# A change to a kernel

A Trainium2 kernel in Tile. Each change is traced through the code before it is run; then its result is given, and at the end why.

## The inputs

From the reference program:

~~~python
D_MODEL = 1024
BATCH = 1
SEQ = 256
DEPTH = 2
MEM_LEN = 256
MLA_HEADS = 8
MLA_NOPE = 64
MLA_ROPE = 32
MLA_V = 64
MLA_Q_RANK = 384
MLA_KV_RANK = 256
ROPE_BASE = 10000.0
NSA_HEADS = 8
NSA_KV_HEADS = 2
NSA_GROUP = NSA_HEADS // NSA_KV_HEADS
NSA_DH = 64
CMP_STRIDE = 16
CMP_BLOCK = 2 * CMP_STRIDE
CMP_HIDDEN = 128
SEL_BLOCK = 64
N_SEL = 16
WINDOW = 512
FORCED_SCORE = 1e4
XA_HEADS = 4
XA_DH = D_MODEL // XA_HEADS
D_FF = 2816
CONV_W = 3
QB = 128
DEEPNORM_ALPHA = (2.0 * DEPTH) ** 0.25
DEEPNORM_BETA = (8.0 * DEPTH) ** -0.25
LN_EPS = 1e-5
RMS_EPS = 1e-6
NEG = -1e30
IN_SPLITS = (
    MLA_Q_RANK,
    MLA_KV_RANK,
    MLA_ROPE,
    NSA_HEADS * NSA_DH,
    NSA_KV_HEADS * NSA_DH,
    NSA_KV_HEADS * NSA_DH,
    NSA_KV_HEADS * NSA_DH,
    NSA_KV_HEADS * NSA_DH,
    NSA_KV_HEADS * NSA_DH,
    NSA_KV_HEADS * NSA_DH,
    NSA_HEADS * 3,
)
IN_COLS = sum(IN_SPLITS)
MIX_WIDTH = MLA_HEADS * MLA_V + NSA_HEADS * NSA_DH
~~~

The reference program's inputs, by name, type and shape:

~~~text
x: float32 [1, 256, 1024]
mem: float32 [1, 256, 1024]
ln_in_g: float32 [1024]
ln_in_b: float32 [1024]
ln_mem_g: float32 [1024]
ln_mem_b: float32 [1024]
w_in: float32 [2, 1024, 1976]
mla_cq_g: float32 [2, 384]
mla_w_uq: float32 [2, 384, 768]
mla_ckv_g: float32 [2, 256]
mla_w_ukv: float32 [2, 256, 1024]
nsa_pe_k: float32 [2, 32, 64]
nsa_w1_k: float32 [2, 2048, 128]
nsa_b1_k: float32 [2, 128]
nsa_w2_k: float32 [2, 128, 64]
nsa_pe_v: float32 [2, 32, 64]
nsa_w1_v: float32 [2, 2048, 128]
nsa_b1_v: float32 [2, 128]
nsa_w2_v: float32 [2, 128, 64]
w_out: float32 [2, 1024, 1024]
ln1_g: float32 [2, 1024]
ln1_b: float32 [2, 1024]
xa_wq: float32 [2, 1024, 1024]
xa_wkv: float32 [2, 1024, 2048]
xa_wo: float32 [2, 1024, 1024]
ln2_g: float32 [2, 1024]
ln2_b: float32 [2, 1024]
ffn_w_up: float32 [2, 1024, 5632]
ffn_conv_w: float32 [2, 3, 5632]
ffn_conv_b: float32 [2, 5632]
ffn_w_down: float32 [2, 2816, 1024]
ln3_g: float32 [2, 1024]
ln3_b: float32 [2, 1024]
~~~

## The kernel

This version passes the check below. Parts that the changes do not touch are left out, as marked.

~~~python
import math
from contextlib import ExitStack
import numpy as np
import concourse.bass as bass
import concourse.tile as tile
from concourse import mybir
from concourse._compat import with_exitstack
F32 = mybir.dt.float32
F32R = mybir.dt.float32r
BF16 = mybir.dt.bfloat16
AF = mybir.ActivationFunctionType
ALU = mybir.AluOpType
AX = mybir.AxisListType
PSUM = bass.MemoryType.PSUM
P = 128
D = 1024
S = 256
DEPTH = 2
NT = S // P
KD = D // P
QR = 384
KVR = 256
NOPE = 64
ROPE = 32
HM = 8
HN = 8
DH = 64
XH = 4
DFF = 2816
NF = DFF // P
NC = 15
ALPHA = (2.0 * DEPTH) ** 0.25
LN_EPS = 1e-5
RMS_EPS = 1e-6
BIG = 1e30
C_CQ, C_CKV, C_NQ, C_KC, C_KS, C_VS, C_KW, C_VW = 0, 384, 672, 1184, 1440, 1568, 1696, 1824
PAR = {}
# ... lines 38 to 44 left out
NPAR = _n
def consts():
    f = np.float32
    ident = np.eye(P, dtype=f)
    q = np.arange(P)[:, None]
    k = np.arange(S)[None, :]
    dist = (P + q - k).astype(f)
    neg = np.where(dist >= 0, -dist, -BIG).astype(f)
    tri = np.where(dist >= 0, 0.0, -BIG).astype(f)
    inv = (np.float32(10000.0) ** (-np.arange(0, ROPE, 2, dtype=f) / np.float32(ROPE))).astype(f)
    ang = np.arange(S, dtype=f)[:, None] * inv[None, :]
    cos, sin = np.cos(ang).astype(f), np.sin(ang).astype(f)
    cs = np.ones((P, S), f)
    cs[64:80], cs[80:96] = cos.T, cos.T
    cs[96:112], cs[112:128] = -sin.T, sin.T
    kcs = np.concatenate([cos, cos, -sin, sin], 1).reshape(NT, P, 64).transpose(1, 0, 2)
    slopes = (2.0 ** (-8.0 * np.arange(1, HN + 1) / HN)).astype(f)
    t = np.arange(S).reshape(NT, P).T[:, :, None, None]
    cend = (np.arange(16) * 16 + 31)[None, None, None, :]
    ok = (cend <= t) & (np.arange(16) < NC)
    ok = np.broadcast_to(ok, (P, NT, HN, 16))
    ctab = np.where(ok, -(slopes * 8.0)[None, None, :, None] * (t - cend), -BIG).astype(f)
    return {
        "c_ident": ident, "c_neg": neg, "c_tri": tri, "c_cs": cs, "c_kcs": np.ascontiguousarray(kcs),
        "c_ctab": np.ascontiguousarray(ctab), "c_cok": np.ascontiguousarray(ok.astype(f)),
    }
CFG = [
    {'attn': 'kc nq1 nq0 par k cmp v mem tab qk0 cq qk1 cps ckv cmt fill av0 qk2 av1 av2 ch qk3 kr mq2 mq0 fill mkv par2 mq1 mq3 av3 mqk2 mqk3 mqk0 mqk1 mav0 mav1 fill mav3 mav2', 'cross': 'q2 q3 q0 q1 qk2 qk3 qk0 v0 v2 v1 qk1 av2 av0 v3 av1 av3', 'ev': [[[0, 0], [1, 0]], [1, 1]], 'fill': 2, 'lnfill': 3, 'vord': (1, 0, 3, 2), 'xt': ('q1', 'k1', 'q0'), 'opt': {'B': 0, 'M': 1, 'C': 0, 'N00': 0, 'N01': 0, 'N10': 0, 'N11': 0, 'N20': 0, 'N21': 0, 'R0': 1, 'R1': 1, 'K': 0, 'H': 0, 'X0': 0, 'X1': 1}, 'lnact': {'in': [0, 1], 'mem': [1, 0], '1': [1, 1], '2': [0, 0], '3': [0, 1]}, 'last': 5, 'natural': 0, 'bank': {'acc0': 'a', 'acc1': 'a', 'fill': 'a', 'proj': 'a', 'pv': 'a', 'mpv': 'b', 'mlav': 'b', 'xpv': 'b', 'nat': 'a', 'lnt': 'b', 'par': 'a', 'projt': 'a', 'cmp': 'b', 'cmps': 'b', 'cmpt': 'a', 'pt': 'b', 'qk': 'b', 'cht': 'a', 'mla': 'a', 'mqk': 'b', 'xq': 'a', 'xqk': 'a', 'xpt': 'b', 'up': 'b'}},
    {'attn': 'kc nq1 nq0 k cmp v qk0 cps ckv cmt av0 qk1 qk2 cq av1 ch av2 qk3 kr mq0 mkv mq3 mq1 av3 mqk0 mq2 mqk1 mqk3 mav0 mav3 mqk2 mav1 mav2', 'cross': 'q0 q1 q2 q3 qk0 v0 v2 av0 v1 qk1 qk2 qk3 v3 av2 av3 av1', 'ev': [[[0, 0], [0, 0]], [1, 1]], 'fill': 2, 'lnfill': 2, 'vord': (0, 1, 2, 3), 'xt': ('q1', 'k1', 'q0'), 'opt': {'B': 0, 'M': 1, 'C': 0, 'N00': 0, 'N01': 0, 'N10': 0, 'N11': 0, 'N20': 0, 'N21': 0, 'R0': 0, 'R1': 0, 'K': 0, 'H': 0, 'X0': 1, 'X1': 1}, 'lnact': {'in': [1, 1], 'mem': [1, 1], '1': [1, 1], '2': [0, 0], '3': [0, 0]}, 'last': 5, 'natural': 1, 'bank': {'acc0': 'a', 'acc1': 'a', 'fill': 'a', 'proj': 'a', 'pv': 'a', 'mpv': 'b', 'mlav': 'b', 'xpv': 'a', 'nat': 'a', 'lnt': 'b', 'par': 'b', 'projt': 'a', 'cmp': 'b', 'cmps': 'b', 'cmpt': 'a', 'pt': 'b', 'qk': 'b', 'cht': 'a', 'mla': 'a', 'mqk': 'a', 'xq': 'b', 'xqk': 'b', 'xpt': 'b', 'up': 'b'}},
]
SIZES = (4, 6, 6)
BUFS = {"a": 4, "b": 4}
@with_exitstack
def trunk(ctx: ExitStack, tc: tile.TileContext, a: dict, out: bass.AP):
    nc = tc.nc
    V, A, G, T = nc.vector, nc.scalar, nc.gpsimd, nc.tensor
    const = ctx.enter_context(tc.tile_pool(name="const", bufs=1))
    wp = ctx.enter_context(tc.tile_pool(name="wp", bufs=1))
    big = ctx.enter_context(tc.tile_pool(name="big", bufs=1))
    tmp = ctx.enter_context(tc.tile_pool(name="tmp", bufs=2))
    st = ctx.enter_context(tc.tile_pool(name="st", bufs=4))
    ps_ = ctx.enter_context(tc.tile_pool(name="ps", bufs=2, space=PSUM))
    cfg = dict(CFG[0])
    def bank(kind):
        tag = cfg['bank'][kind]
        return ps_.tile([P, 512], F32, name=kind, tag=tag, bufs=BUFS[tag])
    def loadc(name, shape, dtype=F32):
        t = const.tile(shape, dtype, name=name, tag=name)
        nc.sync.dma_start(t, a[name])
        return t
    def bcast(vec, n):
        return bass.AP(tensor=vec.tensor, offset=vec.offset, ap=[[0, P], [1, n]])
    RAW, HL, PP = SIZES
    def piece(nk, n, segs, wn=None, cols=None):
        r = wp.tile([P, 1024], F32, name="raw", tag="raw", bufs=RAW)
        rv = r[:, :nk * n].rearrange("p (k n) -> p k n", k=nk)
        for krange, crange, src, *pr in segs:
            p0, p1 = pr[0] if pr else (0, P)
            nc.sync.dma_start(rv[p0:p1, krange[0]:krange[1], crange[0]:crange[1]], src)
        wn = wn or n
        h = wp.tile([P, 1024], F32R, name="hi", tag="hi", bufs=HL)
        lo = wp.tile([P, 1024], F32R, name="lo", tag="lo", bufs=HL)
        hv = h[:, :nk * wn].rearrange("p (k n) -> p k n", k=nk)
        lv = lo[:, :nk * wn].rearrange("p (k n) -> p k n", k=nk)
        for rs, ds in cols or [(lambda v: v, lambda v: v)]:
            x_, h_, l_ = rs(rv), ds(hv), ds(lv)
            A.activation(h_, x_, AF.Copy)
            V.tensor_tensor(l_, x_, h_.bitcast(F32), op=ALU.subtract)
        return hv, lv
    def wmat(w, cuts, ks=KD, cols=None, wn=None):
        n = sum(c1 - c0 for c0, c1 in cuts)
        per = max(1, 1024 // (wn or n))
        out_ = []
        for k0 in range(0, ks, per):
# ... lines 119 to 125 left out
            out_ += [(h[:, i], lo[:, i]) for i in range(k1 - k0)]
        return out_
    def scale_by(o, x, c, act):
        if act:
            A.activation(o, x, AF.Copy, scale=c)
        else:
            V.tensor_scalar(o, x, c, None, op0=ALU.mult)
    def copy_(o, x, act):
        if act:
            A.activation(o, x, AF.Copy)
        else:
            V.tensor_copy(o, x)
    def split(hl, x):
        A.activation(hl[0], x, AF.Copy)
        V.tensor_tensor(hl[1], x, hl[0].bitcast(F32), op=ALU.subtract)
    def mm_nat(o, xh_, xl_, t, ws):
        for k, (h, lo) in enumerate(ws):
            T.matmul(o, xh_[:, t, k], h, start=k == 0, stop=False)
            T.matmul(o, xh_[:, t, k], lo, start=False, stop=False)
            T.matmul(o, xl_[:, t, k], h, start=False, stop=k == len(ws) - 1)
    def mm_tr(o, xh_, xl_, ws, m0):
        ms = slice(m0, m0 + P)
        for k, (h, lo) in enumerate(ws):
            T.matmul(o, h[:, ms], xh_[:, :, k], start=k == 0, stop=False)
            T.matmul(o, h[:, ms], xl_[:, :, k], start=False, stop=False)
            T.matmul(o, lo[:, ms], xh_[:, :, k], start=False, stop=k == len(ws) - 1)
    xn = [big.tile([P, D], F32, name=f"x{t}", tag=f"x{t}") for t in range(NT)]
    nc.sync.dma_start(xn[0], a["x"][0, 0:P, :])
    def load_gb(g, b, tags=("vmla", "k0")):
        ts_ = []
        for v, tag in zip((g, b), tags):
            t = big.tile([P, D], F32, name="gb" + tag, tag=tag)
            nc.sync.dma_start(t, bcast(v, D))
            ts_.append(t)
        return ts_
    nc.sync.dma_start(xn[1], a["x"][0, P:2 * P, :])
    rows = big.tile([1, 2, D], F32, name="rows", tag="oTh")
    for i, v in enumerate(("ln_in_g", "ln_in_b")):
        nc.scalar.dma_start(rows[:, i], a[v].rearrange("(o d) -> o d", o=1))
    ident = loadc("c_ident", [P, P])
    ones = big.tile([P, 512], F32R, name="ones", tag="q0")
    V.memset(ones.bitcast(F32), 1.0)
    def warm(n, cols):
        pw = bank("lnt")
        for i in range(n):
            T.matmul(pw[:, 0:cols], ones[:, 0:P], ones[:, 0:cols], start=i == 0, stop=i == n - 1)
    mhalf = const.tile([P, 1], F32, name="mhalf", tag="mhalf")
    V.memset(mhalf, -0.5)
    def rsqrt(o, x):
        G.tensor_tensor(o, x, mhalf, op=ALU.pow)
    def layer_norm(y, gb, accs=None, act=False):
        mv = st.tile([P, 6], F32, name="mv", tag="mv")
        s6 = None if act else st.tile([P, 2, 6], F32, name="s6", tag="s6")
# ... lines 179 to 185 left out
        if act:
            jk = tmp.tile([P, D], BF16, name="jkn", tag="hs", bufs=1)
            if accs is None:
                A.activation(jk, y, AF.Copy, accum_out=mv[:, 0:1])
                V.tensor_scalar(mv[:, 4:5], mv[:, 0:1], -1.0 / D, None, op0=ALU.mult)
            else:
                V.tensor_scalar(mv[:, 4:5], mv[:, 0:1], mv[:, 1:2], -1.0 / D, op0=ALU.add, op1=ALU.mult)
            A.activation(jk, y, AF.Square, bias=mv[:, 4:5], accum_out=mv[:, 5:6])
            V.tensor_scalar(mv[:, 2:3], mv[:, 5:6], 1.0 / D, LN_EPS, op0=ALU.mult, op1=ALU.add)
            mu, sub = mv[:, 4:5], ALU.add
        else:
            V.bn_aggr(mv[:, 0:2], s6)
            V.tensor_scalar(mv[:, 2:3], mv[:, 1:2], LN_EPS, None, op0=ALU.add)
            mu, sub = mv[:, 0:1], ALU.subtract
        rsqrt(mv[:, 3:4], mv[:, 2:3])
        for c in range(2):
            sl = slice(c * 512, (c + 1) * 512)
            g_, b_ = [v[c] if isinstance(v, list) else v[:, sl] for v in gb]
            V.scalar_tensor_tensor(y[:, sl], y[:, sl], mu, g_, op0=sub, op1=ALU.mult)
            V.scalar_tensor_tensor(y[:, sl], y[:, sl], mv[:, 3:4], b_, op0=ALU.mult, op1=ALU.add)
    def transposed(x, t, xh, xl):
        for c in range(2):
            pt = bank("lnt")
            for i in range(4):
                k = 4 * c + i
                T.transpose(pt[:, i * P:(i + 1) * P], x[:, k * P:(k + 1) * P], ident)
            pv = pt.rearrange("p (k n) -> p k n", k=4)
            h = xh[:, t, 4 * c:4 * c + 4]
            A.activation(h, pv, AF.Copy)
            V.tensor_tensor(xl[:, t, 4 * c:4 * c + 4], pv, h.bitcast(F32), op=ALU.subtract)
    def new_xT():
        return [big.tile([P, NT, KD, P], F32R, name="xT" + s, tag="xT" + s) for s in "hl"]
    warm(8, 256)
    gb = []
    for i in range(2):
        gb.append([bank("fill") for _ in range(2)])
        for c in range(2):
            T.matmul(gb[i][c], ones[0:1, 0:P].bitcast(F32), rows[:, i, c * 512:(c + 1) * 512], start=True, stop=True)
    xh, xl = new_xT()
    for t in range(NT):
# ... lines 226 to 230 left out
    par = const.tile([P, NPAR], F32, name="par", tag="par")
    def load_params(tiles):
        src = {
            "cw": a["ffn_conv_w"].rearrange("l c (f p) -> (l c f) p", p=P),
            "cb": a["ffn_conv_b"].rearrange("l (f p) -> (l f) p", p=P),
            "b1k": a["nsa_b1_k"],
            "b1v": a["nsa_b1_v"],
            "cqg": a["mla_cq_g"].rearrange("l (f p) -> (l f) p", p=P),
            "ckvg": a["mla_ckv_g"].rearrange("l (f p) -> (l f) p", p=P),
            "pek": a["nsa_pe_k"].rearrange("l (i q) d -> (l i) (q d)", q=2),
            "pev": a["nsa_pe_v"].rearrange("l (i q) d -> (l i) (q d)", q=2),
        }
        for tl in tiles:
            prow = tmp.tile([P, P], F32, name="prow", tag="pT", bufs=4)
            m = 0
            for name, (r0, n) in PAR.items():
                i0, i1 = max(r0, tl * P), min(r0 + n * DEPTH, tl * P + P)
                if i0 < i1:
                    nc.sync.dma_start(prow[i0 - tl * P:i1 - tl * P, :], src[name][i0 - r0:i1 - r0, :])
                    m = i1 - tl * P
            pt = bank("par")
            T.transpose(pt[:, :m], prow[:m, :], ident[:m, :m])
            V.tensor_copy(par[:, tl * P:tl * P + m], pt[:, :m])
    def pcol(name, l, i, n=1):
        r0, r = PAR[name]
        c = r0 + l * r + i
        return par[:, c:c + n]
    tri = const.tile([P, S], F32, name="c_tri", tag="c_tri")
    cs = const.tile([P, S], F32, name="c_cs", tag="c_cs")
    kcs = const.tile([P, NT, 64], F32, name="c_kcs", tag="c_kcs")
    ctab = const.tile([P, NT, HN, 16], F32, name="c_ctab", tag="c_ctab")
    cok = const.tile([P, NT, HN, 16], F32, name="c_cok", tag="c_cok")
    alibi = const.tile([P, HN, S], BF16, name="alibi", tag="alibi")
    def load_tables():
        neg = tmp.tile([P, S], F32, name="neg", tag="pT", bufs=4)
        nc.sync.dma_start(neg, a["c_neg"])
        for h in range(HN):
            G.tensor_scalar(alibi[:, h, :], neg, float(8.0 * 2.0 ** (-(h + 1))), None, op0=ALU.mult)
        nc.sync.dma_start(tri, a["c_tri"])
        nc.sync.dma_start(cs, a["c_cs"])
        nc.sync.dma_start(kcs, a["c_kcs"])
        nc.sync.dma_start(ctab, a["c_ctab"])
        nc.sync.dma_start(cok, a["c_cok"])
    mh, ml = [big.tile([P, NT, KD, P], F32R, name="mT" + s, tag="mT" + s) for s in "hl"]
    def mem_norm():
        mb = big.tile([P, NT, D], F32, name="mb", tag="xkl")
        mg = big.tile([P, 2, D], F32, name="mg", tag="xkh")
        mn, mgb = [mb[:, t] for t in range(NT)], [mg[:, i] for i in range(2)]
        for i, v in enumerate(("ln_mem_g", "ln_mem_b")):
            nc.sync.dma_start(mgb[i], bcast(a[v], D))
        for t in range(NT):
            nc.sync.dma_start(mn[t], a["mem"][0, t * P:(t + 1) * P, :])
        for t in range(NT):
            layer_norm(mn[t], mgb, act=cfg['lnact']['mem'][t])
            transposed(mn[t], t, mh, ml)
    class KV:
        pass
    def kv_work(l):
        kv = KV()
        kv.k = [big.tile([P, KD, S], F32R, name="xk" + s, tag="xk" + s) for s in "hl"]
        kv.v = big.tile([P, NT, D], F32, name="xv", tag="xv")
        w = a["xa_wkv"][l]
        def kpart(i):
            ws = wmat(w, [(i * 256, (i + 1) * 256)])
            pa = bank("fill")
            for m in range(2):
                mm_tr(pa[:, m * S:(m + 1) * S], mh, ml, ws, m * P)
            split([k[:, 2 * i:2 * i + 2, :] for k in kv.k], pa.rearrange("p (m n) -> p m n", m=2))
        def vpart(i, hl=None):
            ws = wmat(w, [(D + i * 256, D + (i + 1) * 256)])
            pa = bank("fill")
            for t in range(NT):
                mm_nat(pa[:, t * S:(t + 1) * S], mh, ml, t, ws)
            src = pa.rearrange("p (t n) -> p t n", t=NT)
            if hl is None:
                A.activation(kv.v[:, :, i * 256:(i + 1) * 256], src, AF.Copy)
            else:
                split(hl, src)
        kv.work = [lambda i=i: kpart(i) for i in range(4)]
        kv.vwork = {i: lambda *hl, i=i: vpart(i, *hl) for i in CFG[l]['vord']}
        return kv
    kvs = {}
    def fill(kv, n):
        for _ in range(n):
            if kv.work:
                kv.work.pop(0)()
            elif kv.vwork:
                kv.vwork.pop(next(iter(kv.vwork)))()
    def residual_ln(accs, t, gb, kind):
        layer_norm(xn[t], gb, [accs[t, c] for c in range(2)], act=cfg['lnact'][kind][t])
    def proj(wsf, xTh, xTl):
        accs = {}
        for c in range(2):
            ws = wsf(c)
            for t in range(NT):
                pa = accs[t, c] = bank(f"acc{t}")
                mm_nat(pa, xTh, xTl, t, ws)
        return accs
    for l in range(DEPTH):
        cfg.update(CFG[l])
        w = a["w_in"][l]
        qs = [big.tile([P, 4, S], F32R, name=f"qs{g}", tag=f"q{g}") for g in range(2)]
        kk = [big.tile([P, 2, 2, S], F32R, name=f"kk{g}", tag=f"k{g}") for g in range(2)]
        kc = st.tile([P, 2, 2, 16], F32R, name="kc", tag="kc", bufs=1)
        vsl = big.tile([P, NT, P], F32, name="vsl", tag="vsl")
        vwn = big.tile([P, NT, P], F32, name="vwn", tag="vwn")
        gates = st.tile([P, NT, 24], F32, name="gates", tag="gates", bufs=1)
        kr = st.tile([P, NT, P], F32, name="kr", tag="kr", bufs=1)
        cqn = big.tile([P, NT, 640], F32, name="cqn", tag="vmla")
        def rms(pa, t, n, o):
            jk = tmp.tile([P, 384], F32, name="jk", tag="pT", bufs=4)
            ss = st.tile([P, 4], F32, name="ss", tag="ss")
            A.activation(jk[:, :n], pa[:, :n], AF.Square, accum_out=ss[:, 0:1])
            V.tensor_scalar(ss[:, 1:2], ss[:, 0:1], 1.0 / n, RMS_EPS, op0=ALU.mult, op1=ALU.add)
            rsqrt(ss[:, 2:3], ss[:, 1:2])
            scale_by(cqn[:, t, o:o + n], pa[:, :n], ss[:, 2:3], cfg['opt'][f'R{o > 0:d}'])
        def in_cq():
            ws = wmat(w, [(0, 384)])
            for t in range(NT):
                pa = bank("proj")
                mm_nat(pa[:, :384], xh, xl, t, ws)
                rms(pa, t, QR, 0)
        def in_ckv():
            ws = wmat(w, [(384, 672)])
            for t in range(NT):
# ... lines 356 to 359 left out
                m1 = st.tile([P, 64], F32, name="m1", tag="m1", bufs=2)
# ... lines 361 to 366 left out
        def in_v():
            ws = wmat(w, [(1568, 1696), (1824, 1976)])
            for t in range(NT):
                pa = bank("proj")
                mm_nat(pa[:, :280], xh, xl, t, ws)
                A.activation(vsl[:, t, :], pa[:, 0:128], AF.Copy)
                A.activation(vwn[:, t, :], pa[:, 128:256], AF.Copy)
                A.activation(gates[:, t, :], pa[:, 256:280], AF.Exp, scale=-1.0)
            V.tensor_scalar(gates, gates, 1.0, None, op0=ALU.add)
            V.reciprocal(gates, gates)
        def in_nq(i):
# ... lines 378 to 386 left out
            for g in range(2):
                a0, b0 = (0, 64) if g == 0 else (64, 0)
                hi = qs[g][a0:a0 + 64, 2 * i:2 * i + 2, :]
                A.activation(hi, pv[a0:a0 + 64], AF.Copy)
                V.tensor_tensor(qs[g][b0:b0 + 64, 2 * i:2 * i + 2, :], pv[a0:a0 + 64], hi.bitcast(F32),
                                op=ALU.subtract)
        def in_k():
# ... lines 394 to 398 left out
            for g in range(2):
                a0 = 64 * g
                src = pv[a0:a0 + 64]
                hi = kk[g][a0:a0 + 64, 0]
                A.activation(hi, src, AF.Copy)
                A.activation(kk[g][64 - a0:128 - a0, 0], src, AF.Copy)
                V.tensor_tensor(kk[g][a0:a0 + 64, 1], src, hi.bitcast(F32), op=ALU.subtract)
                G.memset(kk[g][64 - a0:128 - a0, 1].bitcast(F32), 0.0)
        def in_kc():
# ... lines 408 to 415 left out
            for j, nm in ((0, "pek"), (1, "pev")):
                ch, cl = [tmp.tile([P, 272], F32R, name="c2" + s_, tag="pp", bufs=PP) for s_ in "hl"]
                pv = pbs[j].rearrange("p (i q) -> p q i", q=2)
                for g in range(2):
                    for q in range(2):
                        o_ = ch[64 * q:64 * q + 64, g * P:(g + 1) * P]
                        src = pv[64 * g:64 * g + 64, q, :]
                        A.activation(o_, src, AF.Copy)
                        V.tensor_tensor(cl[64 * q:64 * q + 64, g * P:(g + 1) * P], src, o_.bitcast(F32),
                                        op=ALU.subtract)
                c2.append((ch, cl))
            return c2
        def compress(c2):
            hid = bank("cmp")
            for j, s_ in enumerate("kv"):
# ... lines 431 to 435 left out
                for i0 in range(0, 8, 4):
                    h, lo = piece(4, 256, [((0, 4), (s * P, (s + 1) * P), w1[s, :, i0:i0 + 4]) for s in range(2)])
                    for i in range(i0, i0 + 4):
                        o = hid[0:34, j * 256:(j + 1) * 256]
                        c_h, c_l = ch[:, i:i + 265:8], cl[:, i:i + 265:8]
                        T.matmul(o, c_h, h[:, i - i0], start=i == 0, stop=False)
                        T.matmul(o, c_h, lo[:, i - i0], start=False, stop=False)
                        T.matmul(o, c_l, h[:, i - i0], start=False, stop=i == 7)
            hs = tmp.tile([34, 512], F32, name="hs", tag="hs", bufs=1)
            copy_(hs, hid[0:34, :], cfg['opt']['H'])
            pt = bank("cmp")
            for i in range(4):
                T.transpose(pt[:, i * 34:(i + 1) * 34], hs[:, i * P:(i + 1) * P], ident[0:34, 0:34])
            ht = st.tile([P, 2, 2, 34], F32, name="ht", tag="ht", bufs=1)
            A.activation(ht.rearrange("p a b c -> p (a b c)"), pt[:, 0:136], AF.Copy)
            u = st.tile([P, 2, 2, 15], F32, name="u", tag="cu", bufs=1)
            for j, s_ in enumerate("kv"):
                bs = st.tile([P, 1], F32, name="bs", tag="bs")
                V.scalar_tensor_tensor(bs, ht[:, j, 0, 32:33], pcol("b1" + s_, l, 0), ht[:, j, 1, 33:34],
                                       op0=ALU.add, op1=ALU.add)
                V.scalar_tensor_tensor(u[:, j], ht[:, j, 0, 0:32].rearrange("p (g c) -> p g c", g=2)[:, :, 0:15], bs,
                                       ht[:, j, 1, 0:32].rearrange("p (g c) -> p g c", g=2)[:, :, 1:16],
                                       op0=ALU.add, op1=ALU.add)
            uf = u.rearrange("p j g b -> p (j g b)")
            u2 = st.tile([P, 2, 2, 15], F32, name="u2", tag="cu2", bufs=1)
            u2f = u2.rearrange("p j g b -> p (j g b)")
            V.tensor_tensor(u2f, uf, uf, op=ALU.mult)
            V.tensor_scalar(u2f, u2f, 0.044715, 1.0, op0=ALU.mult, op1=ALU.add)
            V.tensor_tensor(u2f, u2f, uf, op=ALU.mult)
            A.activation(u2f, u2f, AF.Tanh, scale=math.sqrt(2.0 / math.pi))
            gk = st.tile([P, 2, 15], F32, name="gek", tag="gek", bufs=1)
            V.scalar_tensor_tensor(gk, u2[:, 0], 1.0, u[:, 0], op0=ALU.add, op1=ALU.mult)
            gv = st.tile([P, 2, 4, 32], F32, name="gev", tag="gev", bufs=1)
            G.memset(gv, 0.0)
            for g in range(2):
                four = lambda v: v[:, 1, g, None, :].to_broadcast([P, 4, NC])
                V.scalar_tensor_tensor(gv[:, g, :, 0:NC], four(u2), 1.0, four(u), op0=ALU.add, op1=ALU.mult)
            w2 = tmp.tile([P, 3, 64], F32, name="w2", tag="w2", bufs=1)
            for i, s_ in enumerate("kkv"):
                nc.sync.dma_start(w2[:, i, :], a["nsa_w2_" + s_][l])
            pc = bank("cmp")
            T.matmul(pc[:, 0:30], w2[:, 0:2, :], gk, start=True, stop=True)
            for g in range(2):
                T.matmul(pc[:, 128 + g * 64:192 + g * 64], gv[:, g].rearrange("p i b -> p (i b)"), w2[:, 2, :],
                         start=True, stop=True)
            pv = pc[:, :30].rearrange("p (g b) -> p g b", g=2)
            V.memset(kc.bitcast(F32), 0.0)
            V.tensor_scalar(kc[:, :, 0, 0:NC], pv, 0.5, None, op0=ALU.mult)
            V.scalar_tensor_tensor(kc[:, :, 1, 0:NC], pv, 0.5, kc[:, :, 0, 0:NC].bitcast(F32),
                                   op0=ALU.mult, op1=ALU.subtract)
            vct = st.tile([P, 2, 64], F32, name="vct", tag="vct", bufs=1)
            V.tensor_scalar(vct, pc[:, 128:256].rearrange("p (g d) -> p g d", g=2), 0.5, None, op0=ALU.mult)
            return vct
        def put_o(po, kt, n=1):
            hi = oh[:, :, kt:kt + n]
            src = po[:, 0:n * S].rearrange("p (j t n) -> p t j n", j=n, t=NT)
            A.activation(hi, src, AF.Copy)
            V.tensor_tensor(ol[:, :, kt:kt + n], src, hi.bitcast(F32), op=ALU.subtract)
        def probs(heads, scale, shape, mult):
            sm = st.tile(shape, F32, name="sm", tag="sm", bufs=8)
            out_ = []
            for parts, tables, sc, kind in heads:
                p = tmp.tile([P, 384], F32, name="p", tag="pp", bufs=PP)
                nm = st.tile([P, 2], F32, name="nm", tag="nm", bufs=8)
                pc = [p[:, 0:128], p[:, 128:384]]
                scs = [sc(sm, i) for i in range(2)]
                for i, ps in enumerate(parts):
                    V.tensor_tensor_reduce(out=pc[i], in0=ps, in1=tables[i], op0=ALU.add, op1=ALU.min,
                                           scale=-scale, scalar=3e38, accum_out=nm[:, i:i + 1])
                for i in range(2):
                    A.activation(pc[i], pc[i], AF.Exp, bias=nm[:, i:i + 1], scale=-1.0, accum_out=scs[i])
                out_.append((p, pc, scs, kind))
            V.reciprocal(sm, sm)
            if mult is not None:
                V.tensor_tensor(sm, sm, mult, op=ALU.mult)
            for p, pc, scs, kind in out_:
                for i in range(2):
                    scale_by(pc[i], pc[i], scs[i], cfg['opt'][f"N{kind}{i}"])
            return [o[0] for o in out_]
        def p_transposed(p, eng):
            pt = bank("pt")
            for c in range(3):
                T.transpose(pt[:, c * P:(c + 1) * P], p[:, c * P:(c + 1) * P], ident)
            t = tmp.tile([P, 384], F32, name="pT", tag="pT", bufs=4)
            if eng == 0:
                A.activation(t, pt[:, :384], AF.Copy)
            else:
                V.tensor_copy(t, pt[:, :384])
            return t
        def pv_mm(o, pt, v0, v1, first, last):
            T.matmul(o, v0, pt[:, 0:256], start=first, stop=False)
            T.matmul(o[:, P:S], v1, pt[:, 256:384], start=False, stop=last)
        ps = {}
        def nsa_qk(j):
# ... lines 530 to 534 left out
            heads = []
            gt = gates.rearrange("p t (g j c) -> p t g j c", g=2, j=4)[:, :, :, j, 1:3]
            n = (4, 2, 1)[cfg['opt']["B"]]
            def flush():
                g0, b0_ = heads[0][0:2]
                gs, bs = (slice(0, 2) if n == 4 else slice(g0, g0 + 1)), (slice(b0_, b0_ + 1) if n == 1 else slice(0, 2))
                ng, nb = gs.stop - gs.start, bs.stop - bs.start
                o = probs([(parts, tb_, lambda sm, t, g=g - gs.start, br=br - bs.start: sm[:, t, g, br:br + 1], br)
                           for g, br, parts, tb_ in heads], 0.125, [P, 2, ng, nb], gt[:, :, gs, bs])
                for (g, br, *_), p in zip(heads, o):
                    ps[j + 4 * g, br] = p
                heads.clear()
# ... lines 547 to 551 left out
                tb = [alibi[:, h, P:S], alibi[:, h, :]]
                for br in range(2):
                    heads.append((g, br, [b0[:, g * S + br * P:g * S + (br + 1) * P], b1[:, br * S:(br + 1) * S]], tb))
                    if len(heads) == n:
                        flush()
        def cmp_probs():
            pb = bank("cmps")
            for t in range(NT):
                for h in range(HN):
                    g, j = divmod(h, 4)
                    c0 = (t * HN + h) * 32
                    T.matmul(pb[:, c0:c0 + 32], qs[g][:, j, t * P:(t + 1) * P], kc[:, g], start=True, stop=True)
            sc = st.tile([P, 256], F32, name="sc", tag="sc", bufs=1)
            f = sc.rearrange("p (a b) -> p a b", b=16)
            pv = pb.rearrange("p (a c b) -> p a c b", c=2, b=16)
            V.tensor_tensor(f, pv[:, :, 1], ctab.rearrange("p t h b -> p (t h) b"), op=ALU.add)
            V.tensor_tensor(f, pv[:, :, 0], f, op=ALU.add)
            mx = st.tile([P, 16], F32, name="cmx", tag="cmx", bufs=1)
            V.tensor_reduce(mx, f, axis=AX.X, op=ALU.max)
            bc = lambda x: x[:, :, None].to_broadcast([P, 16, 16])
            G.tensor_tensor(f, f, bc(mx), op=ALU.subtract)
            A.activation(f, f, AF.Exp, scale=0.125)
            G.tensor_tensor(sc, sc, cok.rearrange("p t h b -> p (t h b)"), op=ALU.mult)
            V.tensor_reduce(mx, f, axis=AX.X, op=ALU.add)
            V.tensor_scalar(mx, mx, 1e-30, None, op0=ALU.max)
            V.reciprocal(mx, mx)
            g0 = gates.rearrange("p t (h c) -> p t h c", c=3)[:, :, :, 0]
            V.tensor_tensor(mx.rearrange("p (t h) -> p t h", t=NT), mx.rearrange("p (t h) -> p t h", t=NT), g0,
                            op=ALU.mult)
            pc = st.tile([P, NT, HN, 32], F32, name="pc", tag="pc", bufs=1)
            G.memset(pc, 0.0)
            V.tensor_tensor(pc.rearrange("p t h b -> p (t h) b")[:, :, 0:16], f, bc(mx), op=ALU.mult)
            return pc
        def cmp_transposed(pc):
            pt = bank("cmpt")
            for g in range(2):
                for t in range(NT):
                    T.transpose(pt[:, g * S + t * P:g * S + (t + 1) * P],
                                pc[:, t, 4 * g:4 * g + 4, :].rearrange("p h b -> p (h b)"), ident)
            pct = st.tile([P, 2, S], F32, name="pct", tag="pct", bufs=1)
            A.activation(pct, pt.rearrange("p (g n) -> p g n", g=2), AF.Copy)
            return pct
        def nsa_av(j, pct, vct):
            pts = {(g, br): p_transposed(ps.pop((j + 4 * g, br)), cfg['ev'][0][br][g]) for br in range(2) for g in range(2)}
            po = bank("pv")
            for br, v in ((0, vsl), (1, vwn)):
                for g in range(2):
                    vs = slice(64 * g, 64 * g + 64)
                    pv_mm(po[vs, 0:S], pts[g, br], v[:, 0, vs], v[:, 1, vs], br == 0, False)
            for g in range(2):
                js = slice(32 * j, 32 * j + 32)
                T.matmul(po[64 * g:64 * g + 64, 0:S], vct[js, g, :], pct[js, g, :], start=False, stop=True)
            put_o(po, j)
        def ch_transposed():
            ch = new_xT()
            for k in range(5):
                pb = bank("cht")
                for t in range(NT):
                    T.transpose(pb[:, t * P:(t + 1) * P], cqn[:, t, k * P:(k + 1) * P], ident)
                gcol = pcol("cqg", l, k) if k < 3 else pcol("ckvg", l, k - 3)
                pv = pb[:, 0:S].rearrange("p (t n) -> p t n", t=NT)
                A.activation(ch[0][:, :, k], pv, AF.Copy, scale=gcol)
                V.scalar_tensor_tensor(ch[1][:, :, k], pv, gcol, ch[0][:, :, k].bitcast(F32),
                                       op0=ALU.mult, op1=ALU.subtract)
            return ch
        def mla_kv(ch):
            ckh, ckl = ch[0][:, :, 3:5], ch[1][:, :, 3:5]
# ... lines 619 to 622 left out
            vmla = big.tile([P, NT, 512], F32, name="vmla", tag="vmla")
            for i in range(2):
# ... lines 625 to 627 left out
                pv = pb.rearrange("p (m n) -> p m n", m=2)
                A.activation(kT[i][0:64, 0:4:2, :], pv[0:64], AF.Copy)
                copy_(kT[i][0:64, 1:4:2, :], pv[64:128], cfg['opt']['K'])
            for t in range(NT):
                pa = bank("mlav")
                mm_nat(pa, ckh, ckl, t, [(h[:, 512:1024], lo[:, 512:1024]) for h, lo in ws])
                A.activation(vmla[:, t, :], pa, AF.Copy)
            return vmla
        def mla_rope_k():
            pb = bank("mla")
            for t in range(NT):
                T.transpose(pb[:, t * P:(t + 1) * P], kr[:, t, :], ident)
            if cfg['opt']['C']:
                V.tensor_copy(kT[0][64:128, 0], pb[64:128, 0:S])
                src = kT[0][64:128, 0:1]
                G.tensor_copy(kT[0][64:128, 1:4], src.to_broadcast([64, 3, S]))
                G.tensor_copy(kT[1][64:128], src.to_broadcast([64, 4, S]))
            else:
                for g in range(2):
                    V.tensor_copy(kT[g][64:128], pb[64:128, None, 0:S].to_broadcast([64, 4, S]))
        def mla_q(ch, hp):
            r2 = lambda v: v.rearrange("p k (h c) -> p (k h) c", h=2)
            cols = [(lambda v: r2(v), lambda v: r2(v)[:, :, 0:96]),
                    (lambda v: r2(v)[:, :, 80:96], lambda v: r2(v)[:, :, 96:112]),
                    (lambda v: r2(v)[:, :, 64:80], lambda v: r2(v)[:, :, 112:128])]
            ws = wmat(a["mla_w_uq"][l], [(hp * 192, (hp + 1) * 192)], ks=3, cols=cols, wn=256)
            pb = bank("mla")
            for i in range(2):
                mm_tr(pb[:, i * S:(i + 1) * S], ch[0], ch[1], ws, i * P)
            j = 2 * (hp % 2)
            V.tensor_tensor(qT[hp // 2][:, j:j + 2, :], pb.rearrange("p (i n) -> p i n", i=2),
                            cs[:, None, :].to_broadcast([P, 2, S]), op=ALU.mult)
        def mla_qk(hp):
            heads = []
            for i in range(2):
                g, j = divmod(2 * hp + i, 4)
                b0 = bank("mqk")
                T.matmul(b0[:, 0:P], qT[g][:, j, 0:P], kT[g][:, j, 0:P], start=True, stop=True)
                T.matmul(b0[:, P:P + S], qT[g][:, j, P:S], kT[g][:, j, :], start=True, stop=True)
                heads.append(([b0[:, 0:128], b0[:, 128:384]], [tri[:, P:S], tri],
                              lambda sm, t, i=i: sm[:, i, t:t + 1], 2))
            if cfg['opt']["M"]:
                o = [probs([h[:2] + (lambda sm, t: sm[:, t:t + 1], 2)], (NOPE + ROPE) ** -0.5, [P, 2], None)[0]
                     for h in heads]
            else:
                o = probs(heads, (NOPE + ROPE) ** -0.5, [P, 2, 2], None)
            for i in range(2):
                ps["m", 2 * hp + i] = o[i]
        def mla_av(hp, vmla):
            pts = [p_transposed(ps.pop(("m", 2 * hp + i)), cfg['ev'][1][i]) for i in range(2)]
            po = bank("mpv")
            for i in range(2):
                vs = slice((2 * hp + i) * 64, (2 * hp + i + 1) * 64)
                pv_mm(po[64 * i:64 * i + 64, 0:S], pts[i], vmla[:, 0, vs], vmla[:, 1, vs], True, True)
            put_o(po, 4 + hp)
        e = {}
        def mla_v():
            e["vmla"] = mla_kv(e["ch"])
        def new_o():
            return [big.tile([P, NT, KD, P], F32R, name="oT" + s, tag="oT" + s) for s in "hl"]
        def mem():
            mem_norm()
            kvs[0] = kv_work(0)
        steps = {
            "kc": lambda: e.update(c2=in_kc()),
            "k": in_k,
            "v": in_v,
            "cq": in_cq,
            "ckv": in_ckv,
            "par": lambda: load_params((0,)),
            "par2": lambda: load_params((1, 2, 3)),
            "tab": load_tables,
            "cmp": lambda: e.update(vct=compress(e["c2"])),
            "mem": mem,
            "cps": lambda: e.update(pc=cmp_probs()),
            "cmt": lambda: e.update(pct=cmp_transposed(e["pc"])),
            "ch": lambda: e.update(ch=ch_transposed()),
            "mkv": mla_v,
            "kr": mla_rope_k,
            "fill": lambda: fill(kvs[l], 1),
        }
        for i in range(4):
            if i < 2:
                steps[f"nq{i}"] = lambda i=i: in_nq(i)
            steps[f"qk{i}"] = lambda i=i: nsa_qk(i)
            steps[f"av{i}"] = lambda i=i: nsa_av(i, e["pct"], e["vct"])
            steps[f"mq{i}"] = lambda i=i: mla_q(e["ch"], i)
            steps[f"mqk{i}"] = lambda i=i: mla_qk(i)
            steps[f"mav{i}"] = lambda i=i: mla_av(i, e["vmla"])
        for name in cfg['attn'].split():
            if name in ("av0", "mav0") and not e.get("o"):
                e["o"] = True
                oh, ol = new_o()
            if name in ("kr", "mq0", "mkv") and "qT" not in e:
                qT = e["qT"] = [big.tile([P, 4, S], F32, name=f"qT{g}", tag=f"q{g}") for g in range(2)]
                kT = [big.tile([P, 4, S], F32, name=f"kT{g}", tag=f"k{g}") for g in range(2)]
# ... lines 724 to 726 left out
        def wout(c):
            c0, c1 = c * 512, (c + 1) * 512
            ws = []
            for i in range(2):
                segs = []
                for g in range(2):
                    r0 = 512 + 256 * g + 128 * i
                    segs.append(((0, 2), (0, 512), wo[r0:r0 + 128, c0:c1].rearrange("(k p) n -> p k n", p=64),
                                 (64 * g, 64 * g + 64)))
                h, lo = piece(2, 512, segs)
                ws += [(h[:, k], lo[:, k]) for k in range(2)]
            return ws + wmat(wo, [(c0, c1)], ks=4)
        accs = proj(wout, oh, ol)
        xh, xl = new_xT()
# ... lines 741 to 746 left out
        oh, ol = [big.tile([P, NT, KD, P], F32R, name="xo" + s, tag="oT" + s) for s in "hl"]
        xscale = 256 ** -0.5
        xp = {}
        def xa_q(i):
            ws = wmat(a["xa_wq"][l], [(i * 256, (i + 1) * 256)])
            pb = bank("xq")
            for m in range(2):
                mm_tr(pb[:, m * S:(m + 1) * S], xh, xl, ws, m * P)
            q = big.tile([P, 2, 2, S], F32R, name="qx", tag=("q0", "q1", "k1")[len(qx) % 3])
            qx[i] = [q[:, 0], q[:, 1]]
            src = pb.rearrange("p (m n) -> p m n", m=2)
            A.activation(qx[i][0], src, AF.Copy, scale=-xscale)
            V.scalar_tensor_tensor(qx[i][1], src, -xscale, qx[i][0].bitcast(F32), op0=ALU.mult, op1=ALU.subtract)
        def xa_qk(hd):
            pb = bank("xqk")
            for t in range(NT):
                o, ts_ = pb[:, t * S:(t + 1) * S], slice(t * P, (t + 1) * P)
                for k in range(2):
                    (qh, ql), (kh, kl) = [q[:, k, ts_] for q in qx[hd]], [x[:, 2 * hd + k] for x in kvs[l].k]
                    T.matmul(o, qh, kh, start=k == 0, stop=False)
                    T.matmul(o, qh, kl, start=False, stop=False)
                    T.matmul(o, ql, kh, start=False, stop=k == 1)
            pv = pb.rearrange("p (t n) -> p t n", t=NT)
            mx = st.tile([P, 2], F32, name="xm", tag="nm", bufs=8)
            V.tensor_reduce(mx, pv, axis=AX.X, op=ALU.min)
            sm = st.tile([P, 2], F32, name="xs", tag="sm", bufs=8)
            p = xp[hd] = [tmp.tile([P, S], F32, name=f"xp{t}", tag="pp", bufs=PP) for t in range(NT)]
# ... lines 774 to 778 left out
        def xa_v(i):
            if not vx:
                vx.extend(big.tile([P, NT, D], F32R, name="xv" + s, tag="xT" + s) for s in "hl")
            v, *hl = [x[:, :, i * 256:(i + 1) * 256] for x in (kvs[l].v, *vx)]
            if i in kvs[l].vwork:
                kvs[l].vwork.pop(i)(hl)
            else:
                split(hl, v)
        def xa_av(hd):
# ... lines 788 to 792 left out
            pT = big.tile([P, 2, 2, S], F32R, name="pTx", tag=cfg['xt'][len(pTx) % len(cfg['xt'])])
# ... lines 794 to 826 left out
        fr = [big.tile([P, KD, S], F32R, name="fr" + s, tag="oT" + s) for s in "hl"]
        def up_piece(j):
# ... lines 829 to 831 left out
            if j < cfg['natural']:
                nt = big.tile([P, NT, 512], F32, name="nat", tag="k1")
# ... lines 834 to 839 left out
            for i in range(2):
# ... lines 841 to 850 left out
                for s in range(2):
                    ft = s * NF + f
                    u = pb[:, s * S:(s + 1) * S]
                    c = tmp.tile([P, S], F32, name="cv", tag=("pp", "pT")[s], bufs=(PP, 4)[s])
# ... lines 855 to 865 left out
        def down_mm(f, w_, t, c):
            h, lo = w_
            fh, fl = down[f]
            ts_ = slice(t * P, (t + 1) * P)
            cs_ = slice(c * 512, (c + 1) * 512)
            o = accs[t, c]
            T.matmul(o, fh[:, ts_], h[:, cs_], start=f == 0, stop=False)
            T.matmul(o, fh[:, ts_], lo[:, cs_], start=False, stop=False)
            T.matmul(o, fl[:, ts_], h[:, cs_], start=False, stop=f == NF - 1)
        def down_w(f):
            return wmat(wdn[f * P:(f + 1) * P], [(0, 1024)], ks=1)[0]
        def down_piece(f):
            w_ = down_w(f)
            for t in range(NT):
                for c in range(2):
                    down_mm(f, w_, t, c)
# ... lines 882 to 909 left out
_INS = ['x', 'mem', 'ln_in_g', 'ln_in_b', 'ln_mem_g', 'ln_mem_b', 'w_in', 'mla_cq_g', 'mla_w_uq', 'mla_ckv_g',
# ... lines 911 to 913 left out
def kernel(**inputs):
# ... lines 915 to 920 left out
    for name, v in given.items():
        arrays[f"in_{name}"] = v
        args[name] = nc.dram_tensor(f"in_{name}", v.shape, mybir.dt.from_np(v.dtype), kind="ExternalInput").ap()
    o = nc.dram_tensor("out_0", (1, S, D), F32, kind="ExternalOutput").ap()
# ... lines 925 to 929 left out
~~~

## The check

Each version is built for the chip and then run in the instruction-level simulator with its race detector on. The run must end, and the outputs must be finite and agree with the reference within bounds. A version can fail by a data race, a semaphore race, a deadlock, NaN or inf, wrong values, a read of memory that it has not written, or a refusal by the build. The simulator fills memory that was never written with NaN and refuses most reads of bytes that still belong to an earlier tile. Tile gives a tile its slot at its first write; tiles of one tag take their slots in the order in which the code first writes them, while other ready work may be reordered; a deadlock over slots is found when the kernel is built.

## Change 1, to the kernel above

~~~diff
--- before.py
+++ after.py
@@ -63,10 +63,13 @@
     cend = (np.arange(16) * 16 + 31)[None, None, None, :]
     ok = (cend <= t) & (np.arange(16) < NC)
     ok = np.broadcast_to(ok, (P, NT, HN, 16))
-    ctab = np.where(ok, -(slopes * 8.0)[None, None, :, None] * (t - cend), -BIG).astype(f)
+    order = np.arange(HN).reshape(2, 4).T.reshape(-1)
+    ctab = np.where(ok, -(slopes[order] * 8.0)[None, None, :, None] * (t - cend), -BIG).astype(f)
+    half = np.repeat(0.5 * np.eye(HN, dtype=f), 16, 0)
     return {
         "c_ident": ident, "c_neg": neg, "c_tri": tri, "c_cs": cs, "c_kcs": np.ascontiguousarray(kcs),
         "c_ctab": np.ascontiguousarray(ctab), "c_cok": np.ascontiguousarray(ok.astype(f)),
+        "c_half": half,
     }
 CFG = [
     {'attn': 'kc nq1 nq0 par k cmp v mem tab qk0 cq qk1 cps ckv cmt fill av0 qk2 av1 av2 ch qk3 kr mq2 mq0 fill mkv par2 mq1 mq3 av3 mqk2 mqk3 mqk0 mqk1 mav0 mav1 fill mav3 mav2', 'cross': 'q2 q3 q0 q1 qk2 qk3 qk0 v0 v2 v1 qk1 av2 av0 v3 av1 av3', 'ev': [[[0, 0], [1, 0]], [1, 1]], 'fill': 2, 'lnfill': 3, 'vord': (1, 0, 3, 2), 'xt': ('q1', 'k1', 'q0'), 'opt': {'B': 0, 'M': 1, 'C': 0, 'N00': 0, 'N01': 0, 'N10': 0, 'N11': 0, 'N20': 0, 'N21': 0, 'R0': 1, 'R1': 1, 'K': 0, 'H': 0, 'X0': 0, 'X1': 1}, 'lnact': {'in': [0, 1], 'mem': [1, 0], '1': [1, 1], '2': [0, 0], '3': [0, 1]}, 'last': 5, 'natural': 0, 'bank': {'acc0': 'a', 'acc1': 'a', 'fill': 'a', 'proj': 'a', 'pv': 'a', 'mpv': 'b', 'mlav': 'b', 'xpv': 'b', 'nat': 'a', 'lnt': 'b', 'par': 'a', 'projt': 'a', 'cmp': 'b', 'cmps': 'b', 'cmpt': 'a', 'pt': 'b', 'qk': 'b', 'cht': 'a', 'mla': 'a', 'mqk': 'b', 'xq': 'a', 'xqk': 'a', 'xpt': 'b', 'up': 'b'}},
@@ -260,6 +263,7 @@
     kcs = const.tile([P, NT, 64], F32, name="c_kcs", tag="c_kcs")
     ctab = const.tile([P, NT, HN, 16], F32, name="c_ctab", tag="c_ctab")
     cok = const.tile([P, NT, HN, 16], F32, name="c_cok", tag="c_cok")
+    half = const.tile([P, HN], F32, name="c_half", tag="c_half")
     alibi = const.tile([P, HN, S], BF16, name="alibi", tag="alibi")
     def load_tables():
         neg = tmp.tile([P, S], F32, name="neg", tag="pT", bufs=4)
@@ -465,26 +469,25 @@
             A.activation(u2f, u2f, AF.Tanh, scale=math.sqrt(2.0 / math.pi))
             gk = st.tile([P, 2, 15], F32, name="gek", tag="gek", bufs=1)
             V.scalar_tensor_tensor(gk, u2[:, 0], 1.0, u[:, 0], op0=ALU.add, op1=ALU.mult)
-            gv = st.tile([P, 2, 4, 32], F32, name="gev", tag="gev", bufs=1)
+            gv = st.tile([P, 4, 2, 16], F32, name="gev", tag="gev", bufs=1)
             G.memset(gv, 0.0)
             for g in range(2):
                 four = lambda v: v[:, 1, g, None, :].to_broadcast([P, 4, NC])
-                V.scalar_tensor_tensor(gv[:, g, :, 0:NC], four(u2), 1.0, four(u), op0=ALU.add, op1=ALU.mult)
+                V.scalar_tensor_tensor(gv[:, :, g, 0:NC], four(u2), 1.0, four(u), op0=ALU.add, op1=ALU.mult)
             w2 = tmp.tile([P, 3, 64], F32, name="w2", tag="w2", bufs=1)
             for i, s_ in enumerate("kkv"):
                 nc.sync.dma_start(w2[:, i, :], a["nsa_w2_" + s_][l])
             pc = bank("cmp")
             T.matmul(pc[:, 0:30], w2[:, 0:2, :], gk, start=True, stop=True)
-            for g in range(2):
-                T.matmul(pc[:, 128 + g * 64:192 + g * 64], gv[:, g].rearrange("p i b -> p (i b)"), w2[:, 2, :],
-                         start=True, stop=True)
+            T.matmul(pc[:, 128:192], gv.rearrange("p j g b -> p (j g b)"), w2[:, 2, :], start=True, stop=True)
             pv = pc[:, :30].rearrange("p (g b) -> p g b", g=2)
             V.memset(kc.bitcast(F32), 0.0)
             V.tensor_scalar(kc[:, :, 0, 0:NC], pv, 0.5, None, op0=ALU.mult)
             V.scalar_tensor_tensor(kc[:, :, 1, 0:NC], pv, 0.5, kc[:, :, 0, 0:NC].bitcast(F32),
                                    op0=ALU.mult, op1=ALU.subtract)
-            vct = st.tile([P, 2, 64], F32, name="vct", tag="vct", bufs=1)
-            V.tensor_scalar(vct, pc[:, 128:256].rearrange("p (g d) -> p g d", g=2), 0.5, None, op0=ALU.mult)
+            vct = st.tile([P, HN, 64], F32, name="vct", tag="vct", bufs=1)
+            V.tensor_tensor(vct, pc[:, None, 128:192].to_broadcast([P, HN, 64]),
+                            half[:, :, None].to_broadcast([P, HN, 64]), op=ALU.mult)
             return vct
         def put_o(po, kt, n=1):
             hi = oh[:, :, kt:kt + n]
@@ -558,7 +561,7 @@
             pb = bank("cmps")
             for t in range(NT):
                 for h in range(HN):
-                    g, j = divmod(h, 4)
+                    j, g = divmod(h, 2)
                     c0 = (t * HN + h) * 32
                     T.matmul(pb[:, c0:c0 + 32], qs[g][:, j, t * P:(t + 1) * P], kc[:, g], start=True, stop=True)
             sc = st.tile([P, 256], F32, name="sc", tag="sc", bufs=1)
@@ -575,21 +578,17 @@
             V.tensor_reduce(mx, f, axis=AX.X, op=ALU.add)
             V.tensor_scalar(mx, mx, 1e-30, None, op0=ALU.max)
             V.reciprocal(mx, mx)
-            g0 = gates.rearrange("p t (h c) -> p t h c", c=3)[:, :, :, 0]
-            V.tensor_tensor(mx.rearrange("p (t h) -> p t h", t=NT), mx.rearrange("p (t h) -> p t h", t=NT), g0,
-                            op=ALU.mult)
-            pc = st.tile([P, NT, HN, 32], F32, name="pc", tag="pc", bufs=1)
-            G.memset(pc, 0.0)
-            V.tensor_tensor(pc.rearrange("p t h b -> p (t h) b")[:, :, 0:16], f, bc(mx), op=ALU.mult)
-            return pc
+            g0 = gates.rearrange("p t (g j c) -> p t j g c", g=2, c=3)[:, :, :, :, 0]
+            m4 = mx.rearrange("p (t j g) -> p t j g", t=NT, g=2)
+            V.tensor_tensor(m4, m4, g0, op=ALU.mult)
+            V.tensor_tensor(f, f, bc(mx), op=ALU.mult)
+            return sc
         def cmp_transposed(pc):
             pt = bank("cmpt")
-            for g in range(2):
-                for t in range(NT):
-                    T.transpose(pt[:, g * S + t * P:g * S + (t + 1) * P],
-                                pc[:, t, 4 * g:4 * g + 4, :].rearrange("p h b -> p (h b)"), ident)
-            pct = st.tile([P, 2, S], F32, name="pct", tag="pct", bufs=1)
-            A.activation(pct, pt.rearrange("p (g n) -> p g n", g=2), AF.Copy)
+            for t in range(NT):
+                T.transpose(pt[:, t * P:(t + 1) * P], pc[:, t * P:(t + 1) * P], ident)
+            pct = st.tile([P, S], F32, name="pct", tag="pct", bufs=1)
+            A.activation(pct, pt[:, 0:S], AF.Copy)
             return pct
         def nsa_av(j, pct, vct):
             pts = {(g, br): p_transposed(ps.pop((j + 4 * g, br)), cfg['ev'][0][br][g]) for br in range(2) for g in range(2)}
@@ -599,8 +598,7 @@
                     vs = slice(64 * g, 64 * g + 64)
                     pv_mm(po[vs, 0:S], pts[g, br], v[:, 0, vs], v[:, 1, vs], br == 0, False)
             for g in range(2):
-                js = slice(32 * j, 32 * j + 32)
-                T.matmul(po[64 * g:64 * g + 64, 0:S], vct[js, g, :], pct[js, g, :], start=False, stop=True)
+                T.matmul(po[64 * g:64 * g + 64, 0:S], vct[:, 2 * j + g, :], pct, start=False, stop=True)
             put_o(po, j)
         def ch_transposed():
             ch = new_xT()
@@ -694,7 +692,7 @@
             "v": in_v,
             "cq": in_cq,
             "ckv": in_ckv,
-            "par": lambda: load_params((0,)),
+            "par": lambda: (load_params((0,)), nc.sync.dma_start(half, a["c_half"])),
             "par2": lambda: load_params((1, 2, 3)),
             "tab": load_tables,
             "cmp": lambda: e.update(vct=compress(e["c2"])),
~~~

### Trace

1. The hunks in order.
   - `consts`: `ctab` is built with `slopes[order]`, and a new array `half` is exported as "c_half".
   - Const pool: a new tile `half` [128, 8], tag "c_half".
   - `compress`: `gv` goes from [P,2,4,32] to [P,4,2,16], two matmuls into `pc` become one at columns 128:192, and `vct` becomes [P,8,64], written by a `V.tensor_tensor`.
   - `cmp_probs`, head loop: `j, g = divmod(h, 2)`.
   - `cmp_probs`, end: the gate view is reordered, the padded `pc` tile goes, and `sc` is scaled in place and returned.
   - `cmp_transposed`: four transposes become two, and `pct` becomes [P, 256].
   - `nsa_av`: the compressed term contracts over all 128 rows.
   - `steps["par"]`: a DMA of `half` is added.

2. Is the head permutation consistent? `np.arange(8).reshape(2, 4).T.reshape(-1)` gives [0,4,1,5,2,6,3,7], so `order[2j+g] = 4g+j`. In the new loop h=0 gives j=0,g=0 (head 0), h=1 gives j=0,g=1 (head 4), h=5 gives j=2,g=1 (head 6) and h=7 gives j=3,g=1 (head 7). `order` at 0, 1, 5 and 7 is 0, 4, 6 and 7. The operand `qs[g][:, j, ...]` is indexed by j and g directly, as before. `cok` is the same for every head. Scores and `ctab` agree.

3. Do the gates follow? A row of `gates` is 24 values, head*3+c with head = 4g+j. The view `"p t (g j c) -> p t j g c"` with g=2, c=3 infers j=4, and taking c=0 leaves strides 24, 3, 12 for t, j, g. `m4` splits 16 as (t j g), so element t*8+2j+g meets gate 4g+j. For j=2, g=1 that is `mx` column 5 and gate head 6, the head in step 2. Each operand has a partition dim and three free dims, the same rank that `gt` has after its own indexing. The in-place write has identical input and output patterns, so no partial overlap arises.

4. Is `f` finite and zero where it must be once the padded tile is gone? Column b=15 has `ctab` -1e30 and `cok` 0. `V.memset(kc.bitcast(F32), 0.0)` makes its score finite. For a query before position 31 all 16 columns are near -1e30, the maximum is the same, the difference is 0, exp gives 1, and the multiply by `cok` gives 0. The sum is clamped to 1e-30, its reciprocal is 1e30, and 0*1e30 is 0. No NaN arises, and all 256 columns of `sc` are written by the first `tensor_tensor`, since `f` views 16*16.

5. Who orders the new in-place multiply against the GpSimd and ScalarE work on `sc`? All go through the one tile, and Tile generates the semaphores from tile accesses. The Trainium skill's Vector page warns that a same-engine read after write is not safe without a wait; `m4` followed by `bc(mx)` is such a pair, and Tile's tracking of `mx` covers it. This closes.

6. Lifetime of `sc`: bufs=1, now held until `cmp_transposed`. In both schedules "cps" precedes "cmt", and the printed lines write no second `sc` before it. Layer 1's first write waits for layer 0's transposes, which depend on nothing from layer 1. There is no cycle.

7. The transposes. `pc[:, t*P:(t+1)*P]` covers columns t*128 to t*128+127, which is (h b) for that t: row 16*(2j+g)+b. At t=0 they land in `pt` columns 0:128 and at t=1 in 128:256. The copy `A.activation(pct, pt[:, 0:S], AF.Copy)` reads only those 256 written columns. `ident` is [P,P], as a 128-row input needs.

8. Row order of `vct`. `gv` in (j g b) order is contiguous, 4*2*16 = 128 columns, so the matmul puts row 32j+16g+b in `pc[:, 128:192]`. Operands: `gv` [128,128] and `w2[:, 2, :]` [128,64], both F32. Row 32j+16g+b equals 16*(2j+g)+b, matching step 7. `G.memset(gv, 0.0)` leaves b=15 zero, and the write `gv[:, :, g, 0:NC]` is [P,4,15] against `four` at [P,4,15].
   The second `start=True` in that bank clears bits, not data, per the Trainium skill's PSUM page. The first product at columns 0:30 is a finished single matmul, so its data stays.

9. The masked product. `half` is eye(8)/2 with each row repeated 16 times, so `half[p, h] = 0.5` only where p//16 == h. `vct[p, h, :]` is thus 0.5*pc on block h and zero elsewhere.
   Is the operand pair legal? `pc[:, None, 128:192]` is the only PSUM input, `half` is in SBUF, and the output is SBUF F32 [P,8,64]. The PSUM page allows VectorE one PSUM tensor input. The zero-step dims resemble `bc(mx)` and the broadcast of `pb` in `mla_rope_k`. All 128 rows of `pc[:, 128:192]` are written by step 8's matmul.

10. The contraction in `nsa_av`. For j=0,g=0, `vct[:, 0, :]` [128,64] against `pct` [128,256] keeps rows 0..15. For j=2,g=1, index 5 keeps rows 80..95, which hold head 6. For j=3,g=1, index 7 keeps rows 112..127. The other rows are exact zeros times finite probabilities. Outputs go to partitions 64g..64g+63, columns 0:256, with `start=False`.
    Have the bits been set there? `pv_mm` with br=0 starts on `o` 0:256 in each half. Quadrants 0-1 and 2-3 are separate zero regions, so g=1's start does not clear g=0. The last matmul carries `stop=True`. K is now 128, the same height as the other matmuls of the group, so no different row tiles meet in one bank.

11. Who fills `half` before its read? Layer 0's list is "kc nq1 nq0 par k cmp ...", so "par" precedes "cmp", and the lambda's tuple evaluates both calls. Layer 1 has no "par", but the const tile is kept and nothing printed rewrites it. The source array is float32 [128,8], since 0.5 times a float32 eye stays float32. How `kernel` merges `consts()` into `given` is left out; the name "c_half" joins the same returned dict as "c_cok".

12. Space, per partition: `vct` 512 to 2048 bytes, `half` 32 new, `gv` 1024 to 512, the `pc` tile 2048 removed, `pct` 2048 to 1024. Net is 1536+32-512-2048-1024 = -2016 bytes before padding. Banks per tag are unchanged in count and order.

13. Weighing. The riskiest new access is the full-height product `vct[:, 2 * j + g, :]` with `pct`, where a wrong row order would mix heads. It is closed by `half = np.repeat(0.5 * np.eye(HN, dtype=f), 16, 0)` together with the (j g b) order of `gv` and `sc`. No fault was found on any printed line. What remains is the unseen intake of constants in `kernel`. The forecast is a pass.

Verdict before the run: it passes the check (chance of passing: 93 in 100).

### Result

The version passed the check. It also gave the right result on a Trainium2 chip.

## Why change 1 passed

A near version read memory that it had not written, or went out of bounds:

~~~text
RuntimeError: Attempt to read data for sbuf tensor c_half_180 (id: 30) accessed memory that's uninitialized
~~~

From that version to this one:

~~~diff
--- before.py
+++ after.py
@@ -276,5 +276,4 @@
         nc.sync.dma_start(ctab, a["c_ctab"])
         nc.sync.dma_start(cok, a["c_cok"])
-        nc.sync.dma_start(half, a["c_half"])
     mh, ml = [big.tile([P, NT, KD, P], F32R, name="mT" + s, tag="mT" + s) for s in "hl"]
     def mem_norm():
@@ -694,5 +693,5 @@
             "cq": in_cq,
             "ckv": in_ckv,
-            "par": lambda: load_params((0,)),
+            "par": lambda: (load_params((0,)), nc.sync.dma_start(half, a["c_half"])),
             "par2": lambda: load_params((1, 2, 3)),
             "tab": load_tables,
~~~

The easiest place to break was the first read of `half`, in `compress`: `half[:, :, None].to_broadcast([P, HN, 64])`. Layer 0's list begins "kc nq1 nq0 par k cmp v mem tab", so a load placed under "tab" is written in the code after "cmp" has already read the tile.

The near version did that: `nc.sync.dma_start(half, a["c_half"])` stood at the end of `load_tables`. Its run stopped with "Attempt to read data for sbuf tensor c_half_180 (id: 30) accessed memory that's uninitialized". Tile orders a read after writes already traced; a load traced later cannot feed it.

This version moves the load into the lambda of "par", which precedes "cmp". Layer 1's list has no "par", but `half` is a const tile with its own tag "c_half" and no printed line rewrites it, so the values last.

The rest holds because `gv`, `sc` and `half` share one row order, 16*(2j+g)+b, so `vct[:, 2 * j + g, :]` is zero outside its block and the 128-row contraction keeps only that head. The deciding rule, write before read in code order, comes from the code and the message.

The trace in hindsight. The forecast was right. Step 11 decided the case: it set "par" before "cmp" and noted that layer 1 keeps the const tile. Step 13 instead ranked the row order in `nsa_av` as the riskiest access; that is a real risk, closed by steps 7 to 10, but the near version broke on the load of `half`.

Recounted: step 12's net is 1536 + 32 - 512 - 2048 - 1024 = -2016 bytes, and step 2's order [0,4,1,5,2,6,3,7] holds.

Step 11 left open how `kernel` takes in "c_half", whose lines are left out; the pass settles that it arrives. Steps 5 and 6 rested on Tile's tracking and on printed lists; the clean run agrees with both.

To carry over. When a change adds a constant tile filled by a step of a configured schedule, find the loading step and the first reading step in each layer's list, and check that the load comes first in the first layer and that nothing rewrites the tile afterwards.
